# A change to a kernel

A Trainium2 kernel in raw Bass. Each change is traced through the code before it is run; then its result is given, and at the end why.

## The inputs

From the reference program:

~~~python
D_MODEL = 1024
BATCH = 1
SEQ = 512
DEPTH = 2
GRID_W = 64
N_MEM = 256
EPS = 1e-6
POOL_WIDTH = D_MODEL // 2
POOL_GROUPS = 4
POOL_GROUP_W = POOL_WIDTH // POOL_GROUPS
POOL_WINDOWS = (2, 4, 8, 16)
MLA_HEADS = 8
MLA_NOPE = 64
MLA_ROPE = 32
MLA_V = 64
MLA_QK = MLA_NOPE + MLA_ROPE
Q_LORA = D_MODEL // 4
KV_LORA = D_MODEL // 8
ROPE_THETA = 10000.0
Q_BLOCK = 128
W_IN_EVEN = POOL_WIDTH + Q_LORA + KV_LORA + MLA_ROPE
MIX_EVEN = POOL_WIDTH + MLA_HEADS * MLA_V
NA_HEADS = 16
NA_HEAD_DIM = 64
NA_KH = 8
NA_KW = 16
NA_WIDTH = NA_HEADS * NA_HEAD_DIM
MEM_HEADS = 4
MEM_HEAD_DIM = D_MODEL // MEM_HEADS
D_FF = 4 * D_MODEL
CTX_LEN = 256
N_RET_HEADS = 4
RET_HEAD_DIM = 128
N_GLA_HEADS = 4
GLA_KEY_DIM = 64
GLA_VAL_DIM = 128
GLA_GATE_RANK = 16
GLA_GATE_NORM = 16.0
D_FF_2 = 4 * D_MODEL
CHUNK = 64
ROPE_BASE = 10000.0
LN2 = 0.6931471805599453
RET_W = N_RET_HEADS * RET_HEAD_DIM
GLA_K = N_GLA_HEADS * GLA_KEY_DIM
GLA_V = N_GLA_HEADS * GLA_VAL_DIM
MIX_W = RET_W + GLA_V
def setup_inputs(seed=0):
    out = dict(first_inputs(seed))
    for name, value in second_inputs(seed + 1).items():
        if name != "x":
            out[name + "_2"] = value
    return out
def setup_inputs(seed=0):
    import zlib
    import numpy as np
    out = dict(_drawn_inputs(seed))
    spreads = {}
    factors = {'mix_norm_g': 4.163,
     'xattn_norm_g': 8.0,
     'mem_q_g': 8.0,
     'mem_tok_norm_g': 8.0,
     'mem_k_g': 8.0,
     'pool_scale': 4.696,
     'q_lora_g': 8.0,
     'kv_lora_g': 8.0,
     'mla_q_g': 8.0,
     'mla_k_g': 8.0,
     'na_q_g': 8.0,
     'na_k_g': 8.0,
     'na_rpb': 7.082,
     'ctx_2': 2.776,
     'norm1_g_2': 8.0,
     'gla_gate_b_2': 8.0,
     'gla_norm_g_2': 28.604,
     'norm2_g_2': 8.0,
     'final_g_2': 7.203}
    for name, (base, spread) in spreads.items():
        noise = np.random.default_rng([zlib.crc32(name.encode()), seed]).standard_normal(out[name].shape)
        drawn = base * np.exp(spread * noise) if base else spread * noise
        out[name] = jnp.asarray(drawn.astype(out[name].dtype))
    for name, factor in factors.items():
        out[name] = (out[name] * factor).astype(out[name].dtype)
    return out
~~~

## The kernel

This version passes the check below. Parts that the changes do not touch are left out, as marked.

~~~python
from contextlib import ExitStack
import concourse.bass as bass
import numpy as np
from concourse import mybir
F = mybir.dt.float32
R = mybir.dt.float32r
ALU = mybir.AluOpType
ACT = mybir.ActivationFunctionType
AX = mybir.AxisListType.X
EPS = 1e-6
S, C, D = 512, 256, 1024
NEG = -1.0e30
# ... lines 13 to 29 left out
class Engine:
    def __init__(self, sem):
        self.sem, self.n, self.queue, self.seen = sem, 0, [], {}
    def wait(self, *tokens):
        for t in tokens:
# ... lines 35 to 39 left out
            sem, value = t
            if self.seen.get(id(sem), 0) < value:
                self.seen[id(sem)] = value
                self.queue.append((None, sem, value))
    def __call__(self, fn, *tokens, inc=True):
        self.wait(*tokens)
        self.queue.append((fn, self.sem if inc else None, 1))
        if inc:
            self.n += 1
            return (self.sem, self.n)
        return None
    def last(self):
        return (self.sem, self.n)
    def emit(self, eng):
        for fn, sem, value in self.queue:
            if fn is None:
                eng.wait_ge(sem, value)
            else:
                ins = fn(eng)
# ... lines 59 to 66 stand in the diff
        self.queue.append((lambda e, d=dst, s=src: e.dma_start(d, s), sem, 16))
        self.count[id(sem)] = self.count.get(id(sem), 0) + 16
        return (sem, self.count[id(sem)])
class Ring:
    def __init__(self, bufs):
        self.bufs, self.free, self.i = bufs, [[] for _ in bufs], -1
    def next(self):
        self.i = (self.i + 1) % len(self.bufs)
        return self.i, self.bufs[self.i], self.free[self.i]
# ... lines 76 to 79 left out
def program(nc, A, out):
    def mark(n):
        MARKS.append((n, sum(1 for q in pe.queue if q[0] is not None)))
    ctx = ExitStack()
    def sem(name):
        return ctx.enter_context(nc.semaphore(name))
    s_pe, s_act, s_dve = sem("s_pe"), sem("s_act"), sem("s_dve")
    s_stg = [sem("s_stg0"), sem("s_stg1")]
    s_out = sem("s_out")
    s_bias = [sem("s_bias0"), sem("s_bias1")]
# ... lines 90 to 96 stand in the diff
    def place(shape, dt=F, offset=None):
        names[0] += 1
        n = int(np.prod(shape[1:])) * 4
        if offset is None:
            offset, at[0] = at[0], at[0] + (n + 31) // 32 * 32
        assert offset + n <= end, (shape, offset, n, end)
        return nc.alloc_sbuf_tensor_at(f"t{names[0]}", shape, dt, offset=offset)
    class Area:
        def __init__(self, base):
            self.at = base
        def __call__(self, shape, dt=F):
# ... lines 108 to 110 left out
    X = place([128, 8, S])
    Y = place([128, 4096])
    CX = Y[:, 0:2048].rearrange("p (k t) -> p k t", k=8)
    memK = Y[:, 0:2048].rearrange("p (k t) -> p k t", k=8)
    memV = Y[:, 2048:4096].rearrange("p (i n) -> p i n", i=2)
    STG = [place([128, 2048]) for _ in range(2)]
# ... lines 117 to 119 left out
    MOD = [place([128, 48, 2]) for _ in range(2)]
    GM = place([128, 4, 8])
    SC = place([128, 16, 2])
    SIL = place([128, 8, 2])
    LG = place([128, 48])
    SQ = Ring([place([128, S]) for _ in range(2)])
    RS = Ring([place([128, S]) for _ in range(2)])
    TMP = Ring([place([128, S]) for _ in range(2)])
    ST4 = Ring([place([128, 4]) for _ in range(8)])
    DYN = at[0]
    HRoff = DYN
    HR = place([128, 2, 8, S + C], R, DYN)
    D1 = DYN + 2 * 8 * (S + C) * 4
    D1S = DYN + 2 * 8 * S * 4
    print("DYN", DYN, "left", end - DYN)
    P = [ctx.enter_context(nc.psum_tensor(f"ps{i}", [128, 512], F)) for i in range(8)]
    bf = [[] for _ in range(8)]
    def cst(name, rows_=128, cols=None):
        o = COFF[name]
        w = dict(CSTS)[name] if cols is None else cols
        return CST[0:rows_, o:o + w]
    def vec(name, i=0, n=1, rows_=128):
        o = VOFF[name] + i
# ... lines 143 to 149 stand in the diff
    groups = [0]
    def load(dst, src, *tokens, s=None, new=False):
        if new:
            groups[0] += 1
            misc["group"] = sem(f"s_load{groups[0]}")
        return sp.load(misc["group"] if s is None else s, dst, src, *tokens)
    plan = []
    def p_cols(name, w, c0s):
        for c0 in c0s:
            plan.append((rows(w)[:, :, c0:c0 + 256], 8, 256))
    def p_ff(w1, w2):
        def one(lst):
            for b in lst:
                plan.append(b)
# ... lines 164 to 166 left out
            one([(rows(w2)[:, 4 * j:4 * j + 4, 512 * b:512 * b + 512], 4, 512) for b in range(2)])
        f1(0)
        for j in range(8):
            if j < 7:
                f1(j + 1)
            f2(j)
    q4 = [0, 256, 512, 768]
# ... lines 174 to 180 stand in the diff
            p_cols("out", A["w_out_o"][0], q4)
        p_cols("mq", A["w_mem_q"][l], q4)
        p_cols("mo", A["w_mem_o"][l], q4)
        p_ff(A["w_ff1"][l], A["w_ff2"][l])
    for l in range(2):
        p_cols("ret", A["w_in_2"][l], range(0, 2048, 256))
        p_cols("gla", A["w_in_2"][l], [2048, 2304, 2560, 2816, 3072, 3328, 3360])
        p_cols("out", A["w_out_2"][l], q4)
        p_ff(A["w_mlp1_2"][l], A["w_mlp2_2"][l])
    class Stream:
        def __init__(self):
            self.dmas, self.convs, self.takes = 0, 0, 0
            self.held = None
            self.landed, self.freed, self.ready = {}, {}, {}
            self.done = {}
        def pump(self, limit):
            while True:
                moved = False
                i = self.dmas
                if i < len(plan) and (i < 2 or i - 2 in self.freed):
                    src, kc, n = plan[i]
                    dst = STG[i % 2][:, 0:kc * n].rearrange("p (k n) -> p k n", k=kc)
# ... lines 203 to 206 left out
                if c < len(plan) and c <= limit and c in self.landed and (c < 2 or c - 2 in self.done):
                    i = c
                    st, hl = STG[i % 2], HL[c % 2]
                    ready = []
# ... lines 211 to 234 left out
    W = Stream()
    def mm(o, l, r, start, stop, *tokens, inc=False):
        return pe(lambda e: e.matmul(o, l, r, start=start, stop=stop, skip_group_check=True), *tokens, inc=inc)
    def tr(o, i, *tokens, inc=False, n=128):
        return pe(lambda e: e.transpose(o, i, cst("ident", n, n)), *tokens, inc=inc)
    def a_fn(o, i, f, *tokens, **kw):
        return act(lambda e: e.activation(o, i, f, **kw), *tokens)
    def exp_ln_tables():
        act.queue.append((lambda e: e.preload_act_table_set("natural_log_exp_and_others"), None, 0))
    def d_tt(o, a, b, op, *tokens):
        return dve(lambda e: e.tensor_tensor(o, a, b, op), *tokens)
    def d_ts(o, a, s1, s2, op0, op1, *tokens):
        return dve(lambda e: e.tensor_scalar(o, a, s1, s2, op0, op1), *tokens) if op1 is not None else \
            dve(lambda e: e.tensor_scalar(o, a, s1, None, op0), *tokens)
    def d_stt(o, a, s1, b, op0, op1, *tokens):
        return dve(lambda e: e.scalar_tensor_tensor(out=o, in0=a, scalar=s1, in1=b, op0=op0, op1=op1), *tokens)
# ... lines 251 to 257 left out
        i, buf, free = RS.next()
# ... lines 259 to 266 left out
    def sumsq(srcs, ones_, bank, off, n, rows_, tokens):
        o = P[bank][0:rows_, off:off + n]
        for j, s_ in enumerate(srcs):
            i, sq, free = SQ.next()
            t = a_fn(sq[0:rows_, 0:n], s_, ACT.Square, free, tokens)
            last = j == len(srcs) - 1
            t = mm(o, ones_, sq[0:rows_, 0:n], j == 0, last, t, bf[bank] if j == 0 else None, inc=True)
            SQ.free[i] = [t]
        return o, t
    def norm_to_hr(src, n, t0, gain, shift, tx, outs=None, ss=None, th=None):
# ... lines 277 to 282 left out
        i, r, t1, t3 = rstd(o, n, 1.0 / D, 128, t)
        bf[bk] = [t1]
        th = [[] for _ in range(8)] if th is None else th
        for k in range(8):
# ... lines 287 to 290 left out
            j, tb, free = TMP.next()
            v = tb[:, 0:n]
            t = d_stt(v, src[:, k, :], gain(k), r, ALU.mult, ALU.mult, t3, free, tx)
            last = t
# ... lines 295 to 299 left out
        RS.free[i] = [t if outs is not None else last]
        return th
    pending, gathered = [], {}
    def gather(seg, src, n, tok):
        ring = (SQ, TMP)[seg]
        i, b, free = ring.next()
        t = a_fn(b[:, 0:n], src, ACT.Square, tok, free)
        ring.free[i] = [t]
        pending.append((seg, b[:, 0:n], n, ring, i, t))
    def flush_gathered():
        for (seg, v, n, ring, i, t) in pending:
            k, _ = gathered.get(seg, (0, None))
            t = mm(P[6 + seg][:, 0:n], cst("ones"), v, k == 0, k == 7, t, bf[6 + seg] if k == 0 else None, inc=True)
            ring.free[i] = [t]
            gathered[seg] = (k + 1, t)
        pending.clear()
    def taken(seg):
        flush_gathered()
# ... lines 318 to 323 stand in the diff
        if keep:
            W.held = (wv, tw)
        tiles = list(range(ncols // 128)) if tiles is None else tiles
        kc = len(kcs)
        lastt = None
        pairs = [tiles[i:i + 2] for i in range(0, len(tiles), 2)]
        held = []
        for pr in pairs:
            base = 3 * setno[0]
            setno[0] ^= 1
            for mi, m in enumerate(pr):
                c0 = m if tiles is not None and isinstance(m, tuple) else 128 * m
                c0 = m[0] if isinstance(m, tuple) else 128 * m
                views = []
                for (t0, n) in segs:
                    if n == 512:
                        views.append((P[base + mi][:, :], t0, n, base + mi))
                    else:
                        views.append((P[base + 2][:, 256 * mi:256 * mi + 256], t0, n, base + 2))
                first = True
                for kk in range(kc):
                    pe.wait(th[kcs[kk]])
                    for (a, b) in ((0, 0), (0, 1), (1, 0)):
                        lastk = kk == kc - 1 and (a, b) == (1, 0)
                        for vi, (pv, t0, n, bk) in enumerate(views):
                            t = mm(pv, wv[a][:, kk, c0:c0 + 128], xr[:, b, kcs[kk], t0:t0 + n],
                                   first, lastk, tw if first else None,
                                   bf[bk] if first and (n == 512 or mi == 0) else None,
                                   inc=lastk and vi == len(views) - 1)
# ... lines 353 to 358 stand in the diff
            cf = []
            for (m, views, t) in held:
                if len(segs) > 1 or segs[0][1] != 512:
                    t = lastt
                reads = evac(m0 + m if not isinstance(m, tuple) else m[1],
                             [(pv, t0, n) for (pv, t0, n, bk) in views], t)
                for (pv, t0, n, bk), rt in zip(views, reads):
                    if n == 512:
                        bf[bk] = [rt]
                    else:
                        cf.append((bk, rt))
            for bk in {b for b, _ in cf}:
                bf[bk] = [rt for b, rt in cf if b == bk]
            held = []
    def lin_tok(toks, evac, th, cb):
        wv, tw = W.held or W.take()
# ... lines 375 to 378 left out
        for ti, i in enumerate(toks):
            bk = base + ti // 2
            pv = P[bk][:, 256 * (ti % 2):256 * (ti % 2) + 256]
            first = True
            for kk in range(8):
                pe.wait(th[kk])
                for (a, b) in ((0, 0), (0, 1), (1, 0)):
                    lastk = kk == 7 and (a, b) == (1, 0)
                    t = mm(pv, cur["HR"][:, b, kk, 128 * i:128 * i + 128], wv[a][:, kk, :], first, lastk,
                           tw if first else None,
# ... lines 389 to 394 stand in the diff
            ends[bk] = t
        for (i, pv, t, bk) in held:
            t = ends[bk]
            got.setdefault(bk, []).append(evac(i, pv, t, cb))
        for bk, l in got.items():
            bf[bk] = l
    tog = [0]
    def cp(o, i, *tokens, scale=None, who=None):
        tog[0] ^= 1
        if tog[0] if who is None else who:
            if scale is not None:
                return a_fn(o, i, ACT.Copy, *tokens, scale=scale)
            return a_fn(o, i, ACT.Copy, *tokens)
        if scale is not None:
# ... lines 409 to 416 stand in the diff
            if b < 24:
                dst = self.bufs[b % 2][:, :].rearrange("p (k n) -> p k n", k=8)
                self.landed[b] = pl.load(s_ada[b % 2], dst, rows(A["ada_w_2"][self.l])[:, :, 256 * b:256 * b + 256],
# ... lines 420 to 446 stand in the diff
        def f1(j):
            i, hid, free = HID.next()
            done = [[] for _ in range(4)]
            def evac(m, views, t):
                rd = []
                for (pv, t0, n) in views:
                    x, tb, fr = TMP.next()
                    v = tb[:, 0:n]
                    u = a_fn(v, pv, ACT.Relu, t, fr)
                    rd.append(u)
                    u = d_tt(v, v, v, ALU.mult, u)
                    w = split(hid[:, 0, m, t0:t0 + n], hid[:, 1, m, t0:t0 + n], v, u, free)
# ... lines 459 to 461 left out
            for b in range(2):
                lin_block(cur["HR"], list(range(8)), segs, evac, 256, th, m0=2 * b)
                raws()
            slots[j] = (i, hid, done)
        def f2(j):
            i, hid, done = slots[j]
            for b in range(2):
                lin_block(hid, list(range(4)), segs, upd(j == 7), 512, done, m0=4 * b)
                HID.free[i] = [pe.last()]
                raws()
        f1(0)
        for j in range(8):
# ... lines 474 to 492 stand in the diff
                if bias is not None:
                    bt, bw = bias(h, qt)
                    t = d_stt(s_.rearrange("p (a b) -> p a b", b=64), o.rearrange("p (a b) -> p a b", b=64), scale,
                              bt, ALU.mult, ALU.add, t, bw, sfree, stf)
                    bf[bk] = [t]
                    t = dve(lambda e, a=st[:, 0:1], b=s_: e.tensor_reduce(a, b, AX, ALU.max), t)
                    t = d_ts(st[:, 1:2], st[:, 0:1], -1.0, None, ALU.mult, None, t)
                    t = a_fn(s_, s_, ACT.Exp, t, bias=st[:, 1:2], scale=1.0, accum_out=st[:, 2:3])
                else:
                    t = dve(lambda e, a=st[:, 0:1], b=o: e.tensor_reduce(a, b, AX, ALU.max), t, stf)
                    t = d_ts(st[:, 1:2], st[:, 0:1], -scale, None, ALU.mult, None, t)
                    t = a_fn(s_, o, ACT.Exp, t, sfree, bias=st[:, 1:2], scale=scale, accum_out=st[:, 2:3])
                    bf[bk] = [t]
                t = dve(lambda e, a=st[:, 3:4], b=st[:, 2:3]: e.reciprocal(a, b), t)
                t = d_ts(s_, s_, st[:, 3:4], None, ALU.mult, None, t)
# ... lines 508 to 513 stand in the diff
                for kt in range(kts):
                    t = tr(P[2 + kt][:, 128 * qt:128 * qt + 128], sb[:, qt, 128 * kt:128 * kt + 128],
                           nrm[qt], bf[2 + kt] if qt == 0 else None, inc=qt == 3)
            SB.free[si] = [t]
            pi, ptb, pfree = PT.next()
            ev = []
            for kt in range(kts):
                u = cp(ptb[:, kt, :], P[2 + kt][:, :], t, pfree)
                bf[2 + kt] = [u]
                ev.append(u)
            hp[h] = (pi, ptb, ev)
        def pv(h):
            pi, ptb, ev = hp[h]
            for m in range(vm):
                bk = 6 + (h + m) % 2
                r0, r1, dst, k = outp(h, m)
                for kt in range(kts):
                    t = mm(P[bk][r0:r1, :], vw(h, kt, m), ptb[:, kt, :], kt == 0, kt == kts - 1, ev[kt],
                           bf[bk] if kt == 0 else None, inc=kt == kts - 1)
                u = out_split(dst, k, r0, r1, P[bk][r0:r1, :], t)
                bf[bk] = u
                th[k] += u
# ... lines 536 to 557 stand in the diff
        j, tb, fr = TMP.next()
        v = tb[0:rows_, 0:n]
        t1 = d_tt(v, o, sin, ALU.mult, t, fr, tok)
        bf[bank] = [t1]
        t2 = d_tt(x, x, cos, ALU.mult, t)
        t3 = d_tt(x, x, v, ALU.add, t1, t2)
        TMP.free[j] = [t3]
        return t3
    def add_x(segs_dst, scale=None):
        def update(last):
            def evac(m, views, t):
                rd = []
                for si, (pv, t0, n) in enumerate(views):
                    dst = segs_dst[si][:, m, :]
# ... lines 572 to 582 left out
    lat = [(0, S)]
# ... lines 584 to 587 left out
    ar = Area(D1)
# ... lines 589 to 597 left out
    def transpose_in(tiles, dst):
        n = 128 * len(tiles)
        ts = []
# ... lines 601 to 611 left out
    misc["sil"] = a_fn(SIL[:, :, :], vec("cvec", 0, 16).rearrange("p (k c) -> p k c", c=2), ACT.Silu)
    exp_ln_tables()
    dc = vec("decay", 0, 16)
    t = a_fn(LG[:, 0:16], dc, ACT.Exp)
    t1 = d_ts(LG[:, 16:32], LG[:, 0:16], -1.0, 1.0, ALU.mult, ALU.add, t)
    t2 = a_fn(LG[:, 32:48], LG[:, 16:32], ACT.Ln, t1)
    t = d_stt(LG[:, 0:16], LG[:, 16:32], -1.0, LG[:, 0:16], ALU.add, ALU.add, t1)
    t = dve(lambda e: e.reciprocal(LG[:, 16:32], LG[:, 16:32]), t, t2)
    t = d_tt(LG[:, 0:16], LG[:, 0:16], LG[:, 16:32], ALU.mult, t)
    t = d_tt(LG[:, 0:16], LG[:, 32:48], LG[:, 0:16], ALU.subtract, t, t2)
    for l in range(2):
        t = d_ts(LG[:, 8 * l + 4:8 * l + 8], LG[:, 8 * l + 4:8 * l + 8], -1.0, None, ALU.mult, None, t)
# ... lines 624 to 633 stand in the diff
    def ev_v(i, pv, t, cb):
        u = cp(memV[:, i - 4, 256 * cb:256 * cb + 256], pv, t, who=cb % 2)
        memt.append(u)
# ... lines 637 to 645 stand in the diff
        th = norm_to_hr(X, S, 0, lambda k: vec("mix_g0", k), None, xt[0])
        ar = Area(D1S)
        M = ar([128, 2, 8, S], R)
        CQ = ar([128, 2, S])
        CKV = ar([128, S])
        KR = ar([128, S])
        U = ar([128, S + 32])
        U2 = ar([128, S + 32])
        INV = ar([128, 4, S])
        PW = ar([128, 4, 128])
        WQ = ar([128, 2, 768])
        WKV = ar([128, 1024])
        tw = load(INV[:, :, :], A["poolinv"], new=True)
        tw = load(PW[:, :, :], A["pool_w"][0].rearrange("g c d -> c g d"))
        tw = load(WQ[:, :, :], rows(A["w_uq"][0]))
        tw = load(WKV[:, :], A["w_ukv"][0])
# ... lines 662 to 668 stand in the diff
                cp_ = d_cp(U[:, 16:16 + S], pv, t, busy[0])
                a, b = U, U2
                lo, hi = 8, 8 + S + 15
                t1 = d_tt(b[:, lo:hi], a[:, lo - 1:hi - 1], a[:, lo:hi], ALU.add, cp_)
                a, b = b, a
                step = 1
                for _ in range(m):
                    lo, hi = lo + step, hi - step
                    if step == 4:
                        lo, hi = 16, 16 + S
                    t1 = d_tt(b[:, lo:hi], a[:, lo - step:hi - step], a[:, lo + step:hi + step], ALU.add, t1)
# ... lines 680 to 711 stand in the diff
        SN = a2([96, S])
        SB = Ring([a2([128, 4, S]) for _ in range(2)])
        V = a3([128, 4, 512])
        QK = Ring([a2([96, 2, S]), a3([96, 2, S])])
        PT = Ring([a2([128, 4, S]), ar([128, 4, S])])
        WKVh = WKV[:, :].rearrange("p (h n) -> p h n", n=128)
# ... lines 718 to 757 stand in the diff
            self.a, self.top, self.b = a, top, b
        def __call__(self, shape, dt=F):
            n = int(np.prod(shape[1:])) * 4
            return self.a(shape, dt) if self.a.at + n <= self.top else self.b(shape, dt)
    def neighbourhood():
        barrier()
        HR = cur["HR"]
        th = norm_to_hr(X, S, 0, lambda k: vec("mix_g1", k), None, xt[0], ss=taken(0))
        ar = Area(D1S)
        M = place([128, 2, 8, S], R, ar.at)
# ... lines 768 to 778 stand in the diff
        def evv(i, pv, t, cb):
# ... lines 780 to 789 stand in the diff
        PT = Ring([a2([128, 4, S]) for _ in range(2)])
        BT = Ring([a2([128, 16, 64]) for _ in range(2)])
        t_b = [misc["bounce"]]
        bt = {}
        def biasof(h):
            if h not in bt:
                i, b, free = BT.next()
                g = A["bounce"]
                for half in range(2):
                    base = 128 + 64 * 465 * h + 15 - 31 * half
                    src = bass.AP(g.tensor, base, [[464, 64], [31, 16], [1, 64]])
                    t = load(b[64 * half:64 * half + 64, :, :], src, free, t_b, s=s_bias[i])
# ... lines 802 to 805 left out
        def bias(h, qt):
# ... lines 807 to 811 left out
        def scores(h, qt):
            a, b = hp(h)
            return [(Q[a:b, h // 2, 128 * qt:128 * qt + 128], K[a:b, h // 2, :])]
        t2 = softmax_attention(16, 512, SB, PT, scores, 0.125, bias,
                               lambda h, kt, m: V[:, kt, 64 * h:64 * h + 64], 1, lambda h: nt[h // 2],
                               lambda h, m: (*hp(h), M, h // 2))
        return M, t2
    def mem_attention(l):
        barrier()
        HR = cur["HR"]
        th = norm_to_hr(X, S, 0, lambda k: vec(f"xat_g{l}", k), None, xt[0], ss=taken(0))
        ar = Area(D1S)
        Q = ar([128, 8, S])
        SB = Ring([ar([128, 4, 256]) for _ in range(2)])
        PT = Ring([ar([128, 2, S]) for _ in range(2)])
        tqs = []
# ... lines 828 to 846 stand in the diff
            lin_block(xr, list(range(8)), segs, upd(True), 256, th, m0=2 * b)
        xt[0] = [dve.last()]
    def out_split(dst, k, r0, r1, src, tok):
        t = a_fn(dst[r0:r1, 0, k, 0:S], src, ACT.Copy, tok)
        return [t, d_tt(dst[r0:r1, 1, k, 0:S], src, dst[r0:r1, 0, k, 0:S].bitcast(F), ALU.subtract, t)]
    ZB = place([128, 128], F, D1 + 60000)
# ... lines 853 to 855 left out
    t = load(A["bounce"][0:128].rearrange("(a n) -> a n", a=1), ZB[0:1, :], tz, s=s_bounce)
    t = load(A["bounce"][128 + n_rpb:256 + n_rpb].rearrange("(a n) -> a n", a=1), ZB[0:1, :], tz, s=s_bounce)
# ... lines 858 to 866 left out
        xr, th = pool_and_mla() if l == 0 else neighbourhood()
# ... lines 868 to 870 left out
        xr, th = mem_attention(l)
# ... lines 872 to 875 left out
        th = norm_to_hr(X, S, 0, lambda k: vec(f"ff_g{l}", k), None, xt[0], ss=taken(0))
        feed_forward(lat, th, add_x([X]), ada=l)
# ... lines 878 to 881 left out
    ar = Area(D1)
# ... lines 883 to 896 left out
        th = norm_to_hr(X, S, 0, lambda k: GM[:, 0, k:k + 1], lambda k: MOD[l][:, o + k, 0:1], [t, xt[0]],
                        ss=taken(0))
# ... lines 899 to 902 left out
    def hybrid(l, need_ctx):
        T = S + C
        mark('B2proj_ret')
        barrier()
        th = norm_mod(l, 0, f"n1_g{l}", True)
        ar = Area(D1)
        MR = ar([128, 4, T])
        Q = ar([128, 4, T])
        K = ar([128, 4, T])
# ... lines 912 to 928 stand in the diff
            def ev(m, views, t):
                return [a_fn(dst[:, m - off, t0:t0 + n], pv, ACT.Silu, t) for (pv, t0, n) in views]
            return ev
        def ev_v(dst, scale=None):
            def ev(i, pv, t, cb):
                return cp(dst[:, i, 256 * cb:256 * cb + 256], pv, t, who=i // 2 % 2)
            return ev
        for b in range(2):
            lin_block(HR, list(range(8)), segs_q, ev_qk, 256, th, m0=2 * b)
        for b in range(2, 4):
            lin_block(HR, list(range(8)), both, ev_qk, 256, th, m0=2 * b)
        for b in range(2):
            lin_tok(list(range(6)), ev_v(V), th, b)
# ... lines 942 to 953 stand in the diff
            for (bk, pv, t0, n) in views:
                j, tb, fr = TMP.next()
                v = tb[:, 0:n]
                t = a_fn(v, pv, ACT.Copy, o_t, fr)
                bf[bk] = [t]
                if is_ret:
                    o = P[7][:, 0:n]
                    t2 = mm(o, cst("ones"), v, True, True, t, bf[7], inc=True)
                    t = d_stt(v, o, -1.0 / 128, v, ALU.mult, ALU.add, t2)
                    bf[7] = [t]
                o, t2 = sumsq([v], cst("ones"), 6, 0, n, 128, [t])
                i, r, t1, t3 = rstd(o, n, 1.0 / 128, 128, t2)
# ... lines 966 to 974 left out
        for h in range(4):
# ... lines 976 to 979 left out
            def key_tile(i, q0, n, first, last, obank, ocols):
# ... lines 981 to 983 left out
                j, a, fr = SQ.next()
# ... lines 985 to 1010 left out
        ar = Area(D1 + 4 * T * 4)
# ... lines 1012 to 1030 left out
        lin_block(HR, list(range(8)), segs_q, ev_gqk, 256, th, m0=0)
        lin_block(HR, list(range(8)), both, ev_gqk, 256, th, m0=2, keep=True)
# ... lines 1033 to 1038 left out
        lin_block(HR, list(range(8)), both, ev_d, 256, th, tiles=[(128, 0)])
# ... lines 1040 to 1045 left out
        G = a2([128, 6, 256])
        QD = a2([128, 2, T])
# ... lines 1048 to 1171 left out
        th = [[] for _ in range(8)]
# ... lines 1173 to 1181 left out
        th = norm_mod(l, 1, f"n2_g{l}", need_ctx)
# ... lines 1183 to 1188 left out
    ar = Area(D1)
    XN = ar([128, 8, S])
    OT = [ar([128, D]) for _ in range(4)]
    tn = norm_to_hr(X, S, 0, lambda k: vec("fin_g", k), None, xt[0], outs=XN, ss=taken(0))
    for i in range(4):
        ev = []
# ... lines 1195 to 1204 left out
    sp.wait(t_o)
# ... lines 1206 to 1253 left out
    fr = (f4(10000.0) ** (-np.arange(16, dtype=f4) / f4(16))).astype(f4)
# ... lines 1255 to 1259 left out
    fr = (f4(10000.0) ** (-np.arange(32, dtype=f4) / f4(32))).astype(f4)
    row, cl = (np.arange(S) // 64).astype(f4), (np.arange(S) % 64).astype(f4)
    ar = (row[None, :] * fr[:, None]).astype(f4).astype(np.float64)
# ... lines 1263 to 1283 left out
    two = {"mix_g": "mix_norm_g", "xat_g": "xattn_norm_g", "ff_g": "ff_norm_g", "mq_g": "mem_q_g",
           "n1_g": "norm1_g_2", "n2_g": "norm2_g_2", "gla_g": "gla_norm_g_2", "ada_b": "ada_b_2"}
# ... lines 1286 to 1307 left out
def build(nc, arrays):
    A = {n: nc.dram_tensor(f"in_{n}", x.shape, F, kind="ExternalInput").ap() for n, x in arrays.items()}
    A["bounce"] = nc.dram_tensor("bounce", (16 * 64 * 465 + 256,), F).ap()
# ... lines 1311 to 1320 left out
~~~

## The check

Each version is built for the chip and then run in the instruction-level simulator with its race detector on. The run must end, and the outputs must be finite and agree with the reference within bounds. A version can fail by a data race, a semaphore race, a deadlock, NaN or inf, wrong values, a read of memory that it has not written, or a refusal by the build. The simulator fills memory that was never written with NaN and refuses most reads of bytes that still belong to an earlier tile.

## Change 1, to the kernel above

~~~diff
--- before.py
+++ after.py
@@ -59,8 +59,8 @@
                 if sem is not None:
                     ins.then_inc(sem, value)
 class Loader(Engine):
-    def __init__(self):
-        super().__init__(None)
+    def __init__(self, sem=None):
+        super().__init__(sem)
         self.count = {}
     def load(self, sem, dst, src, *tokens):
         self.wait(*tokens)
@@ -90,7 +90,7 @@
     s_bounce = sem("s_bounce")
     s_ada = [sem("s_ada0"), sem("s_ada1")]
     pe, act, dve = Engine(s_pe), Engine(s_act), Engine(s_dve)
-    sp, pl = Loader(), Loader()
+    sp, pl = Loader(), Loader(sem("s_pool"))
     at = [16512]
     end = 229344
     names = [0]
@@ -143,7 +143,7 @@
         return VEC[0:rows_, o:o + n]
     cur = {"HR": HR}
     def barrier(*engines):
-        every = [e.last() for e in (pe, act, dve) if e.n]
+        every = [e.last() for e in (pe, act, dve, pl) if e.n]
         for e in engines or (pe, act, dve, sp, pl):
             e.wait(*every)
     misc = {}
@@ -174,7 +174,7 @@
     p_cols("kv", A["w_mem_kv"], range(0, 2048, 256))
     for l in range(2):
         if l == 0:
-            p_cols("in", A["w_in_e"][0], [0, 256, 512, 672])
+            p_cols("in", A["w_in_e"][0], [672, 512, 0, 256])
             p_cols("out", A["w_out_e"][0], q4)
         else:
             p_cols("qkv", A["w_qkv_o"][0], range(0, 3072, 256))
@@ -318,6 +318,20 @@
         k, t = gathered.pop(seg)
         assert k == 8
         return 6 + seg, P[6 + seg][:, 0:(S, C)[seg]], t
+    side = []
+    def tick():
+        while side:
+            try:
+                next(side[0])
+                return
+            except StopIteration:
+                side.pop(0)
+    def finish_side(g=None):
+        while side and (g is None or g in side):
+            tick()
+    def later(g):
+        side.append(g)
+        return g
     setno = [0]
     def lin_block(xr, kcs, segs, evac, ncols, th, tiles=None, m0=0, keep=False):
         wv, tw = W.held or W.take()
@@ -353,6 +367,7 @@
                         first = False
                 lastt = t
                 held.append((m, views, t))
+                tick()
             if pr is pairs[-1] and not keep:
                 W.give(lastt)
             flush_gathered()
@@ -389,6 +404,8 @@
                            bf[bk] if first and ti % 2 == 0 else None, inc=lastk)
                     first = False
             held.append((i, pv, t, bk))
+            if ti % 2:
+                tick()
         W.give(t)
         got, ends = {}, {}
         for (i, pv, t, bk) in held:
@@ -409,8 +426,9 @@
             return d_ts(o, i, scale, None, ALU.mult, None, *tokens)
         return d_cp(o, i, *tokens)
     class Modulation:
-        def __init__(self, l, bufs):
+        def __init__(self, l, bufs, accs):
             self.l, self.bufs, self.at, self.landed, self.freed = l, bufs, 0, {}, {}
+            self.accs = accs
             self.load(0)
             self.load(1)
         def load(self, b):
@@ -420,27 +438,44 @@
                                          self.freed.get(b - 2))
         def step(self):
             b, l = self.at, self.l
-            if b == 24:
+            if b > 24:
                 return
             self.at += 1
-            wv = self.bufs[b % 2][:, :].rearrange("p (k n) -> p k n", k=8)
-            for m in range(2):
-                o = P[7][:, 2 * m:2 * m + 2]
+            if b > 0:
+                i, acc, t = self.acc
+                for m in range(2):
+                    for c in range(2):
+                        t = mm(P[7][:, 2 * m + c:2 * m + c + 1], acc[:, c, 128 * m:128 * m + 128],
+                               cst("ones", 128, 1), True, True, t, bf[7] if m == 0 and c == 0 else None,
+                               inc=m == 1 and c == 1) or t
+                self.accs.free[i] = [t]
+                for m in range(2):
+                    k = 2 * (b - 1) + m
+                    u = d_ts(MOD[l][:, k, :], P[7][:, 2 * m:2 * m + 2], vec(f"ada_b{l}", k), None, ALU.add, None, t)
+                bf[7] = [u]
+            if b < 24:
+                wv = self.bufs[b % 2][:, :].rearrange("p (k n) -> p k n", k=8)
+                i, acc, free = self.accs.next()
+                ts = [None, None]
                 for kk in range(8):
-                    t = mm(o, wv[:, kk, 128 * m:128 * m + 128], SIL[:, kk, :], kk == 0, kk == 7,
-                           self.landed[b], misc["sil"], bf[7] if kk == 0 and m == 0 else None, inc=kk == 7)
-            self.freed[b] = t
-            self.load(b + 2)
-            for m in range(2):
-                k = 2 * b + m
-                u = d_ts(MOD[l][:, k, :], P[7][:, 2 * m:2 * m + 2], vec(f"ada_b{l}", k), None, ALU.add, None, t)
-            bf[7] = [u]
+                    for c in range(2):
+                        x, o, w = SIL[:, kk, c:c + 1], acc[:, c, :], wv[:, kk, :]
+                        if kk == 0:
+                            ts[c] = pl(lambda e, x=x, o=o, w=w: e.tensor_scalar(o, w, x, None, ALU.mult),
+                                       self.landed[b], misc["sil"], free)
+                        else:
+                            ts[c] = pl(lambda e, x=x, o=o, w=w: e.scalar_tensor_tensor(
+                                out=o, in0=w, scalar=x, in1=o, op0=ALU.mult, op1=ALU.add), ts[c])
+                self.acc = (i, acc, ts[1])
+                self.freed[b] = ts[1]
+                self.load(b + 2)
     def feed_forward(segs, th, upd, ada=None):
         T = S + C if ada is None else S
         ar = Area(DYN + 2 * 8 * T * 4)
         HID = Ring([ar([128, 2, 4, T], R) for _ in range(2)])
         slots = {}
-        mod = None if ada is None else Modulation(ada, [ar([128, 2048]) for _ in range(2)])
+        mod = None if ada is None else Modulation(ada, [ar([128, 2048]) for _ in range(2)],
+                                                     Ring([ar([128, 2, 256]) for _ in range(2)]))
         def raws():
             if mod is not None:
                 mod.step()
@@ -474,19 +509,20 @@
             if j < 7:
                 f1(j + 1)
             f2(j)
-    def softmax_attention(nh, nk, SB, PT, scores, scale, bias, vw, vm, done_in, outp):
+    def softmax_attention(nh, nk, SB, PT, scores, scale, bias, vw, vm, done_in, outp, release=None):
         kts = nk // 128
         th = [[] for _ in range(8)]
         hs, hp = {}, {}
         def sc(h):
             si, sb, sfree = SB.next()
+            ready = done_in(h)
             nrm = []
             for qt in range(4):
                 bk = qt % 2
                 o = P[bk][:, 0:nk]
                 prs = scores(h, qt)
                 for x, (l, r) in enumerate(prs):
-                    t = mm(o, l, r, x == 0, x == len(prs) - 1, done_in(h), bf[bk] if x == 0 else None,
+                    t = mm(o, l, r, x == 0, x == len(prs) - 1, ready, bf[bk] if x == 0 else None,
                            inc=x == len(prs) - 1)
                 k, st, stf = ST4.next()
                 s_ = sb[:, qt, :]
@@ -508,6 +544,8 @@
                 ST4.free[k] = [t]
                 nrm.append(t)
             hs[h] = (si, sb, nrm)
+            if release is not None:
+                release(h, pe.last())
         def tp(h):
             si, sb, nrm = hs[h]
             for qt in range(4):
@@ -536,22 +574,31 @@
                 PT.free[pi] = [t]
         sc(0)
         for h in range(nh):
+            tick()
             if h + 1 < nh:
                 sc(h + 1)
+            tick()
             if h:
                 pv(h - 1)
             tp(h)
+            tick()
         pv(nh - 1)
         return th
-    def head_norm(srcs, n, ones_, inv_n, rows_, gains, dsts, tok, bank=6):
-        o, t = sumsq(srcs, ones_, bank, 0, n, rows_, tok)
+    def head_norm(srcs, n, ones_, inv_n, rows_, gains, dsts, tok, res, bank=6):
+        sq = []
+        for s_ in srcs:
+            i, b, free = SQ.next()
+            sq.append((i, b[0:rows_, 0:n], a_fn(b[0:rows_, 0:n], s_, ACT.Square, free, tok)))
+        yield
+        o = P[bank][0:rows_, 0:n]
+        for j, (i, b, t) in enumerate(sq):
+            t = mm(o, ones_, b, j == 0, j == len(sq) - 1, t, bf[bank] if j == 0 else None, inc=True)
+            SQ.free[i] = [t]
         i, r, t1, t3 = rstd(o, n, inv_n, rows_, t)
         bf[bank] = [t1]
-        res = []
         for s_, g, d_ in zip(srcs, gains, dsts):
             res.append(d_stt(d_, s_, g, r, ALU.mult, ALU.mult, t3, tok))
         RS.free[i] = [res[-1]]
-        return res
     def rotate(x, n, perm, rows_, cos, sin, tok, bank=7):
         o = P[bank][0:rows_, 0:n]
         t = mm(o, perm, x, True, True, tok, bf[bank], inc=True)
@@ -624,10 +671,14 @@
     misc["lg"] = t
     mark('memkv')
     th = norm_to_hr(MT, C, S, lambda k: vec("mt_g", k), None, tm)
-    memt = []
+    memt, memn = [], []
     def ev_k(m, views, t):
         u = d_cp(memK[:, m, :], views[0][0], t)
         memt.append(u)
+        if m % 2:
+            v = [memK[:, m - 1 + j, :] for j in range(2)]
+            later(head_norm(v, C, cst("ones"), 1.0 / 256, 128, [vec("mk_g", 0), vec("mk_g", 1)], v, memt[m - 1:m + 1],
+                            memn, bank=6))
         return [u]
     for b in range(4):
         lin_block(HR, list(range(8)), [(S, C)], ev_k, 256, th, m0=2 * b)
@@ -637,9 +688,7 @@
         return u
     for b in range(4):
         lin_tok([4, 5], ev_v, th, b)
-    for h in range(4):
-        v = [memK[:, 2 * h + j, :] for j in range(2)]
-        memt += head_norm(v, C, cst("ones"), 1.0 / 256, 128, [vec("mk_g", 0), vec("mk_g", 1)], v, memt[:8])
+    finish_side()
     def pool_and_mla():
         barrier()
         HR = cur["HR"]
@@ -662,7 +711,17 @@
         z = dve(lambda e: e.memset(U[:, :], 0.0))
         z = dve(lambda e: e.memset(U2[:, :], 0.0))
         busy = [z]
-        got, mt = {}, {}
+        got, mt, gens = {}, {}, {}
+        tq, tkv = [], []
+        def mix(m, x, tb, t1):
+            yield
+            o = P[6 + m % 2][:, :]
+            t2 = mm(o, PW[:, m, :], tb[:, :], True, True, t1, tw, bf[6 + m % 2], inc=True)
+            TMP.free[x] = [t2]
+            t3 = a_fn(M[:, 0, m, :], o, ACT.Copy, t2, scale=vec("pool_s", m))
+            t3 = d_stt(M[:, 1, m, :], o, vec("pool_s", m), M[:, 0, m, :].bitcast(F), ALU.mult, ALU.subtract, t3)
+            bf[6 + m % 2] = [t3]
+            mt[m] = [t3]
         def ev(m, views, t):
             pv = views[0][0]
             if m < 4:
@@ -680,32 +739,30 @@
                     a, b = b, a
                     step *= 2
                 t1 = d_tt(b[:, 16:16 + S], a[:, 16:16 + S], INV[:, m, :], ALU.mult, t1, tw)
-                t1 = d_tt(b[:, 16:16 + S], b[:, 16:16 + S], pv, ALU.subtract, t1)
-                rd = t1
-                o = P[7][:, :]
-                t2 = mm(o, PW[:, m, :], b[:, 16:16 + S], True, True, t1, tw, bf[7], inc=True)
-                t3 = a_fn(M[:, 0, m, :], o, ACT.Copy, t2, scale=vec("pool_s", m))
-                t3 = d_stt(M[:, 1, m, :], o, vec("pool_s", m), M[:, 0, m, :].bitcast(F), ALU.mult, ALU.subtract, t3)
-                bf[7] = [t3]
-                mt[m] = [t3]
-                z1 = dve(lambda e: e.memset(U[:, :], 0.0), t3)
-                z1 = dve(lambda e: e.memset(U2[:, :], 0.0), z1)
-                busy[0] = z1
-                return [rd]
+                if m > 1:
+                    finish_side(gens[m - 2])
+                x, tb, fr = TMP.next()
+                t1 = d_tt(tb[:, :], b[:, 16:16 + S], pv, ALU.subtract, t1, fr)
+                z1 = dve(lambda e: e.memset(U[:, :], 0.0), t1)
+                busy[0] = dve(lambda e: e.memset(U2[:, :], 0.0), z1)
+                gens[m] = later(mix(m, x, tb, t1))
+                return [t1]
             if m < 6:
                 got[m] = d_cp(CQ[:, m - 4, :], pv, t)
+                if m == 5:
+                    v = [CQ[:, 0, :], CQ[:, 1, :]]
+                    later(head_norm(v, S, cst("ones"), 1.0 / 256, 128, [vec("ql_g", 0), vec("ql_g", 1)], v,
+                                    [got[4], got[5]], tq, bank=6))
             elif m == 6:
                 got[m] = d_cp(CKV[:, :], pv, t)
+                later(head_norm([CKV[:, :]], S, cst("ones"), 1.0 / 128, 128, [vec("kvl_g", 0)], [CKV[:, :]],
+                                [got[6]], tkv, bank=7))
             else:
                 got[m] = a_fn(KR[64:96, :], pv[96:128, :], ACT.Copy, t)
             return [got[m]]
-        for b in range(3):
+        lin_block(HR, list(range(8)), lat, ev, 256, th, tiles=[(96, 6), (128, 7)])
+        for b in (2, 0, 1):
             lin_block(HR, list(range(8)), lat, ev, 256, th, m0=2 * b)
-        lin_block(HR, list(range(8)), lat, ev, 256, th, tiles=[(96, 6), (128, 7)])
-        v = [CQ[:, 0, :], CQ[:, 1, :]]
-        tq = head_norm(v, S, cst("ones"), 1.0 / 256, 128, [vec("ql_g", 0), vec("ql_g", 1)], v, [got[4], got[5]])
-        v = [CKV[:, :]]
-        tkv = head_norm(v, S, cst("ones"), 1.0 / 128, 128, [vec("kvl_g", 0)], v, [got[6]])
         barrier(act, dve, sp)
         a2, a3 = Area(HRoff), Area(D1S + 2 * 16384 + 8192)
         CS = a2([96, S])
@@ -718,40 +775,56 @@
         tr_ = load(CS[:, :], A["cos96"], new=True)
         tr_ = load(SN[:, :], A["sin96"])
         tv = []
+        qk, preps = {}, {}
+        def prep(h):
+            i, b, free = QK.next()
+            x = [b[:, 0, :], b[:, 1, :]]
+            ones_ = cst("ones", 96, 96)
+            for kk in range(2):
+                t = mm(P[6][0:96, :], WQ[:, kk, 96 * h:96 * h + 96], CQ[:, kk, :], kk == 0, kk == 1,
+                       bf[6] if kk == 0 else None, tq, inc=kk == 1)
+            u0 = a_fn(x[0], P[6][0:96, :], ACT.Copy, t, free)
+            bf[6] = [u0]
+            t = mm(P[7][0:64, :], WKVh[:, h, 0:64], CKV[:, :], True, True, bf[7], tkv, inc=True)
+            u1 = a_fn(x[1][64:96, :], KR[64:96, :], ACT.Copy, free)
+            u1 = a_fn(x[1][0:64, :], P[7][0:64, :], ACT.Copy, t, free)
+            bf[7] = [u1]
+            res = [[], []]
+            two = [head_norm([x[a]], S, ones_, 1.0 / 96, 96, [vec(("mlaq_g", "mlak_g")[a], 0, 1, 96)], [x[a]],
+                             [(u0, u1)[a]], res[a], bank=6 + a) for a in range(2)]
+            for g in two:
+                next(g)
+            yield
+            for g in two:
+                for _ in g:
+                    pass
+            yield
+            done = [rotate(x[a], S, cst("perm96", 96, 96), 96, CS[:, :], SN[:, :], res[a] + [tr_], bank=6 + a)
+                    for a in range(2)]
+            qk[h] = (i, x[0], x[1], done)
+        preps[0] = later(prep(0))
+        tick()
         for i in range(4):
             t = mm(P[i][:, :].rearrange("p (h n) -> p h n", n=64), CKV[:, 128 * i:128 * i + 128], WKVh[:, :, 64:128],
                    True, True, bf[i], tkv, inc=True)
             u = cp(V[:, i, :], P[i][:, :], t)
             bf[i] = [u]
             tv.append(u)
-        qk = {}
-        def prep(h):
-            i, b, free = QK.next()
-            q, k = b[:, 0, :], b[:, 1, :]
-            for kk in range(2):
-                t = mm(P[4][0:96, :], WQ[:, kk, 96 * h:96 * h + 96], CQ[:, kk, :], kk == 0, kk == 1,
-                       bf[4] if kk == 0 else None, tq, inc=kk == 1)
-            t = a_fn(q, P[4][0:96, :], ACT.Copy, t, free)
-            bf[4] = [t]
-            t = head_norm([q], S, cst("ones", 96, 96), 1.0 / 96, 96, [vec("mlaq_g", 0, 1, 96)], [q], [t])
-            tq_ = rotate(q, S, cst("perm96", 96, 96), 96, CS[:, :], SN[:, :], t + [tr_])
-            t = mm(P[5][0:64, :], WKVh[:, h, 0:64], CKV[:, :], True, True, bf[5], tkv, inc=True)
-            t = a_fn(k[0:64, :], P[5][0:64, :], ACT.Copy, t, free)
-            bf[5] = [t]
-            u = a_fn(k[64:96, :], KR[64:96, :], ACT.Copy, free)
-            t = head_norm([k], S, cst("ones", 96, 96), 1.0 / 96, 96, [vec("mlak_g", 0, 1, 96)], [k], [t, u])
-            tk_ = rotate(k, S, cst("perm96", 96, 96), 96, CS[:, :], SN[:, :], t + [tr_])
-            qk[h] = (i, q, k, [tq_, tk_])
+        tick()
+        preps[1] = later(prep(1))
         def scores(h, qt):
-            if h not in qk:
-                prep(h)
             i, q, k, t = qk[h]
-            QK.free[i] = [(s_pe, pe.n + 4 - qt)]
             return [(q[:, 128 * qt:128 * qt + 128], k[:, :])]
+        def release(h, t):
+            QK.free[qk[h][0]] = [t]
+            if h + 2 < 8:
+                preps[h + 2] = later(prep(h + 2))
+        def ready(h):
+            finish_side(preps[h])
+            return tv + qk[h][3]
         t2 = softmax_attention(8, 512, SB, PT, scores, 96 ** -0.5, None,
-                               lambda h, kt, m: V[:, kt, 64 * h:64 * h + 64], 1,
-                               lambda h: (prep(h) if h not in qk else None, tv + qk[h][3])[1],
-                               lambda h, m: (64 * (h % 2), 64 * (h % 2) + 64, M, 4 + h // 2))
+                               lambda h, kt, m: V[:, kt, 64 * h:64 * h + 64], 1, ready,
+                               lambda h, m: (64 * (h % 2), 64 * (h % 2) + 64, M, 4 + h // 2), release)
         return M, [mt[k] if k < 4 else t2[k] for k in range(8)]
     class AreaPair:
         def __init__(self, a, top, b):
@@ -768,11 +841,12 @@
         Q = ar([128, 8, S])
         K = ar([128, 8, S])
         V = ar([128, 4, D])
-        tqk, nt = [], [[] for _ in range(8)]
+        gens, nt = {}, [[] for _ in range(8)]
         def ev(m, views, t):
             dst = (Q if m < 8 else K)[:, m % 8, :]
             u = cp(dst, views[0][0], t)
-            tqk.append(u)
+            gens[m] = later(head_norm([dst], S, cst("blk64"), 1.0 / 64, 128, [vec("naq_g" if m < 8 else "nak_g")],
+                                      [dst], [u], nt[m % 8], bank=6 + m % 2))
             return [u]
         for b in range(8):
             lin_block(HR, list(range(8)), lat, ev, 256, th, m0=2 * b)
@@ -780,10 +854,7 @@
             return cp(V[:, i, 256 * cb:256 * cb + 256], pv, t, who=i // 2 % 2)
         for b in range(4):
             lin_tok(list(range(4)), evv, th, b)
-        for m in range(16):
-            v = [(Q if m < 8 else K)[:, m % 8, :]]
-            nt[m % 8] += head_norm(v, S, cst("blk64"), 1.0 / 64, 128, [vec("naq_g" if m < 8 else "nak_g")], v,
-                                   [tqk[m]], bank=6 + m % 2)
+        finish_side()
         barrier(act, dve, sp)
         a2 = AreaPair(Area(HRoff), HRoff + 32768, ar)
         SB = Ring([a2([128, 4, S]) for _ in range(2)])
@@ -828,19 +899,24 @@
         def ev(m, views, t):
             u = cp(Q[:, m, :], views[0][0], t)
             tqs.append(u)
+            if m % 2:
+                h = m // 2
+                v = [Q[:, 2 * h + j, :] for j in range(2)]
+                gens[h] = later(head_norm(v, S, cst("ones"), 1.0 / 256, 128,
+                                          [vec(f"mq_g{l}", 0), vec(f"mq_g{l}", 1)], v, tqs[2 * h:2 * h + 2],
+                                          tn[h], bank=6 + h % 2))
             return [u]
+        tn, gens = [[] for _ in range(4)], {}
         for b in range(4):
             lin_block(HR, list(range(8)), lat, ev, 256, th, m0=2 * b)
-        tn = []
-        for h in range(4):
-            v = [Q[:, 2 * h + j, :] for j in range(2)]
-            tn.append(head_norm(v, S, cst("ones"), 1.0 / 256, 128, [vec(f"mq_g{l}", 0), vec(f"mq_g{l}", 1)], v,
-                                tqs[2 * h:2 * h + 2], bank=6 + h % 2))
+        def ready(h):
+            finish_side(gens[h])
+            return [tn[h], memt, memn]
         t2 = softmax_attention(4, 256, SB, PT,
                                lambda h, qt: [(Q[:, 2 * h + j, 128 * qt:128 * qt + 128], memK[:, 2 * h + j, :])
                                               for j in range(2)],
                                1.0 / 16, None, lambda h, kt, m: memV[:, kt, 256 * h + 128 * m:256 * h + 128 * m + 128],
-                               2, lambda h: [tn[h], memt], lambda h, m: (0, 128, HR, 2 * h + m))
+                               2, ready, lambda h, m: (0, 128, HR, 2 * h + m))
         return HR, t2
     def project_out(xr, segs, th, upd):
         for b in range(4):
@@ -912,17 +988,24 @@
         V = ar([128, 6, 512])
         CT = ar([128, XR])
         DR = ar([128, XR])
-        tq, tk = {}, {}
         segs_q = both if need_ctx else lat
+        t_r = load(CT[:, 0:S], A["cos2d"], new=True)
+        t_r = load(CT[:, S:2 * S], A["sin2d"])
+        t_d = load(DR[:, :], A["drel"], new=True)
+        def turned(x, t, bank):
+            yield
+            rotate(x, S, cst("perm2d"), 128, CT[:, 0:S], CT[:, S:2 * S], [t, t_r], bank=bank)
         def ev_qk(m, views, t):
             rd = []
             for (pv, t0, n) in views:
                 if m < 4:
                     u = a_fn(Q[:, m, t0:t0 + n], pv, ACT.Copy, t, scale=128 ** -0.5)
-                    tq.setdefault(m, []).append(u)
+                    x = Q[:, m, 0:S]
                 else:
                     u = d_cp(K[:, m - 4, t0:t0 + n], pv, t)
-                    tk.setdefault(m - 4, []).append(u)
+                    x = K[:, m - 4, 0:S]
+                if t0 == 0:
+                    later(turned(x, u, 6 + m % 2))
                 rd.append(u)
             return rd
         def ev_gate(dst, off):
@@ -942,12 +1025,7 @@
         for b in range(2):
             lin_block(HR, list(range(8)), segs_q, ev_gate(MR, 0), 256, th, m0=2 * b)
         exp_ln_tables()
-        t_r = load(CT[:, 0:S], A["cos2d"], new=True)
-        t_r = load(CT[:, S:2 * S], A["sin2d"])
-        t_d = load(DR[:, :], A["drel"], new=True)
-        for m in range(4):
-            rotate(Q[:, m, 0:S], S, cst("perm2d"), 128, CT[:, 0:S], CT[:, S:2 * S], tq[m] + [t_r], bank=6)
-            rotate(K[:, m, 0:S], S, cst("perm2d"), 128, CT[:, 0:S], CT[:, S:2 * S], tk[m] + [t_r], bank=7)
+        finish_side()
         barrier()
         dve.wait(t_d)
         def finish(h, o_t, views, is_ret, dst):
~~~

### Trace

1. Hunks, in order.
   - `Loader` takes a semaphore; `pl` gets `s_pool`; `barrier` adds `pl`.
   - Plan "in" becomes `[672, 512, 0, 256]`.
   - `side`, `tick`, `finish_side`, `later` are added, with ticks in `lin_block` and `lin_tok`.
   - `Modulation` multiplies on GpSimd into `accs`, then PE sums into `P[7]`.
   - `softmax_attention` calls `done_in` once, gains `release`, and ticks.
   - `head_norm` becomes a generator with one yield (SQ, RS, banks 6 and 7).
   - memkv norms are deferred; pool mixing goes through TMP and `mix`; MLA `prep` becomes a generator on banks 6 and 7.
   - neighbourhood, mem and hybrid work is deferred; the CT and DR loads move earlier.

2. `s_pool`. `Engine.__call__` adds one per GpSimd compute, while `load` increments the DMA semaphore passed to it. So `pl.n` counts exactly the increments of `s_pool`, and value n means that all n instructions completed. The Trainium skill's GPSIMD page says a Pool instruction completes once all eight cores do and its writes have landed. In `step` the accumulation also waits on `ts[c]`, so consecutive updates of one `acc` half are ordered.

3. Modulation trips.
   - b=0: the first branch is skipped; `tensor_scalar` writes `acc[:, c, :]` for kk=0, then 14 `scalar_tensor_tensor` instructions follow. `freed[0] = ts[1]`, the last of 16, so a wait on it covers both halves, and `load(2)` waits for it.
   - b=1: PE waits for that token, writes columns 0 to 3 of `P[7]`, and sets `accs.free[0]`. GpSimd then takes slot 1.
   - b=2: slot 1 is summed and slot 0 reused with its free token.
   - b=24: only the sum runs, with k = 46, 47.

   `f1` and `f2` call `raws` 16 times each, 32 in all, and 25 are needed. That leaves no missing MOD column.

4. Does the sum equal the old product? `acc[p, c, j]` is the sum over kk of `w[p, kk, j] * SIL[p, kk, c]`; the matmul with a [128,1] column of "ones" sums over p. Elsewhere `cst("ones")` is scaled by `inv_n` separately, so it is one. Each of the four matmuls has start and stop set on its own column. The skill's PSUM page says `first_mm` clears bits and not data, so the earlier columns survive. `d_ts` waits on the fourth matmul.

5. Legality and space. All GpSimd operands are SBUF fp32: `SIL` is a [128,1] scalar, and the buffers and `acc` have 256 columns. No PSUM operand appears. Whether GpSimd takes `scalar_tensor_tensor` is not stated by the Trainium skill; nothing printed contradicts it. Accs start at D1S+32768+16384 and add 4096 bytes, ending at D1S+53248, inside what neighbourhood takes from D1S (M, Q, K, V and BT together reach D1S+57344). That region was last used before `mem_attention`, whose own area ends at 32768, and its `barrier()` makes `pl` wait. Later phases wait for `pl.last()`.

6. SQ is held across a yield, and its free list is updated only in the second half. Can another `SQ.next()` hit a live slot? `tick` advances only `side[0]`, so a second generator starts after the first has finished. `prep` opens two norms with one slot each and finishes both before yielding again. The other users, `sumsq` and `gather`, run in norms, projections and feed-forward. Side is emptied before these: memkv and neighbourhood call `finish_side()`, hybrid too, and the attentions finish their last generator by `ready` at the latest. No stale slot is handed out.

7. Pool block order. The plan gives 672 first, matching tiles (96,6), columns 768–895, and (128,7), whose rows 96–127 are 896–927; then b = 2, 0, 1. Queue by hand:
   - Block one: CKV's norm is queued.
   - Block b=2: two ticks complete it, so `tkv` is filled; m=5 queues CQ's norm.
   - Block b=0: two ticks finish that, filling `tq`; mix0 and mix1 are queued.
   - Block b=1: mix0 is entered, then finished, and mix1 entered. At m=2 mix0 is gone; at m=3 `finish_side(gens[1])` runs mix1 and enters mix2.

   TMP slots for m=2 and m=3 therefore carry the free tokens set by mix0 and mix1. mix2 and mix3 outlive `barrier(act, dve, sp)`.

8. Do mix2 and mix3 read something overwritten after the barrier? From D1S: M ends at 32768, CQ 36864, CKV 38912, KR 40960, U 43136, U2 45312, INV 53504, PW 55552. `a3` starts at 40960 and takes 8192+4096, ending at 53248. PW begins at 53504, 256 bytes above. TMP and M are outside `a2`. `tb` is read by PE with token t1, and `TMP.free` is set before `rotate` can take the slot, since prep0 stands behind mix3 in FIFO order. The overlap question closes on 53248 < 53504.

9. MLA preps. First tick: mix2 finishes, mix3 enters. The V loop uses the already filled `tkv`. Second tick: mix3 finishes, prep0 runs its first phase. `ready(0)` drives prep0 to the end. WQ and WKV: mix0's matmul already waited for `tw` on PE. QK slot 0 for prep2: `release(0, pe.last())` sets the free token before prep2 is queued, and qt=3's matmul increments. For h=6 and h=7 `h + 2 < 8` fails; the queue is already empty at `ready(7)`.

10. Banks 6 and 7 are shared by `pv`, `prep`, `mix` and norms. Each phase waits on `bf` at its first matmul and sets `bf` to its last reader before yielding: `bf[6] = [u0]`, `bf[7] = [u1]`, `bf[bank] = [t1]`. `pv` runs without a tick inside. A multi-call gather in P[6] only happens with side empty. So no accumulation is interrupted.

11. Other deferred work. `memt[m - 1:m + 1]` is sliced while memt holds only K tokens; `ready` adds `memn`. Neighbourhood fills `nt` by reference, finished before attention. In mem, `tn` and `gens` exist before `lin_block` runs `ev`. Hybrid's `turned` waits on the copy's token and `t_r`; `finish_side()` and `barrier()` precede the consumers. CT and DR are loaded after the opening `barrier()`, which includes `sp`, into their own Area pieces. XR is in a left-out line, but both old and new loads fill the same slices.

12. Deadlock: every token names an instruction already queued when it is waited on, and the old forward token `(s_pe, pe.n + 4 - qt)` is removed. Queue order is therefore a valid execution order, GpSimd included.

13. Weighing. No fault was followed to a failure. The riskiest new accesses are mix2 and mix3 after the barrier, closed by PW lying above 53248, and the held SQ slots, closed by FIFO `tick`. Left-out bodies of `rstd` and `lin_tok`, and acceptance of the GpSimd fused operation, remain as residue. The forecast is a pass.

Verdict before the run: it passes the check (chance of passing: 80 in 100).

### Result

The version was refused by the build.

~~~text
ValueError: I-29651: Engine Pool is invalid for TensorScalarPtr instruction. Must be DVE. A scalar_tensor_tensor runs only on the Vector engine (DVE), and the compiler refuses the program. Use nc.vector.scalar_tensor_tensor
  line 1299, in program: @block.gpsimd
  line 1301, in _: pl.emit(e)
  line 58, in emit: ins = fn(eng)
  line 467, in <lambda>: ts[c] = pl(lambda e, x=x, o=o, w=w: e.scalar_tensor_tensor(
~~~

## Trying a fix

The message refuses a `scalar_tensor_tensor` in the `@block.gpsimd` block: Engine Pool is invalid for its TensorScalarPtr instruction. Step 5 of the trace named this operation and left its acceptance open. Line 467 is the `kk > 0` branch in `Modulation.step`, which change 1 moved onto `pl`. The `tensor_scalar` for `kk == 0` stands earlier in the queue and was emitted without complaint, for both values of `c`. This repair keeps the accumulation on GpSimd without the fused form: a product into scratch, then an add. The scratch needs its own bytes and both orderings: add after product, next product after the last add. Widening each `accs` buffer from two rows to four supplies that. The other `scalar_tensor_tensor`, in `d_stt`, runs on `dve`, so no second printed place has the slip.

~~~diff
--- before.py
+++ after.py
@@ -465,6 +465,7 @@
                                        self.landed[b], misc["sil"], free)
                         else:
-                            ts[c] = pl(lambda e, x=x, o=o, w=w: e.scalar_tensor_tensor(
-                                out=o, in0=w, scalar=x, in1=o, op0=ALU.mult, op1=ALU.add), ts[c])
+                            s = acc[:, 2 + c, :]
+                            u = pl(lambda e, x=x, s=s, w=w: e.tensor_scalar(s, w, x, None, ALU.mult), ts[c])
+                            ts[c] = pl(lambda e, o=o, s=s: e.tensor_tensor(o, o, s, ALU.add), u)
                 self.acc = (i, acc, ts[1])
                 self.freed[b] = ts[1]
@@ -476,5 +477,5 @@
         slots = {}
         mod = None if ada is None else Modulation(ada, [ar([128, 2048]) for _ in range(2)],
-                                                     Ring([ar([128, 2, 256]) for _ in range(2)]))
+                                                     Ring([ar([128, 4, 256]) for _ in range(2)]))
         def raws():
             if mod is not None:
~~~

Both remaining GpSimd forms are separate: the `tensor_scalar` already emitted and a plain `tensor_tensor` on SBUF. Each step now issues 2 + 28 = 30 instructions, the last being the add behind `ts[1]`, so `freed` and `self.acc` still cover everything. The two buffers take 8192 bytes, ending at D1S + 57344, which is also where neighbourhood's use ends. The main risk is a fault in the deferred work that the refusal hid; a pass is likelier than not. Chance of passing: 74 in 100.

The patched version passed the check.

The run confirms that the build accepts `tensor_scalar` and `tensor_tensor` on GpSimd here, and that the split accumulation passes; the patched version was not run on a chip. The patch cures the fault and keeps the offload. It gives up the fused form, with 28 instructions in place of 14 per step, and 4096 more bytes. The `c == 1` product, the last printed use of `w`, could instead be written over `w`, which would spare half the scratch.

## Why change 1 failed

The rule that decides the case comes from the message: a `scalar_tensor_tensor` runs only on the Vector engine. It holds whatever the operands' memory, dtype and order, so the SBUF operands and the waits between updates could not make the instruction legal.

Before the change, the printed code issued this form only through `d_stt` on `dve`, the product with `SIL` was a matmul on the PE, and the printed uses of `pl` were loads and waits.

On a chip. The build refuses this version, so no program exists and nothing reaches a chip.

The trace in hindsight. Step 5 went wrong. It reached the right instruction, found its acceptance on GpSimd unconfirmed, and took the lack of a contradiction as enough. Step 13 left the point as residue and still forecast a pass.

That printed code was a warning: a compute opcode that is new to a queue is an unproven pair of engine and opcode, and deserved to be ranked first. The Trainium skill's GPSIMD page names `tensor_tensor` among that engine's operations, and the patched version builds its add from it.

Step 6 names `sumsq` and `gather` as the other users of SQ and leaves out `key_tile`, which also calls `SQ.next()`. Its conclusion stands, since `key_tile` comes after hybrid's `finish_side()`.

To carry over. When a change moves an instruction to another engine, check that the engine accepts that very opcode, and count silence in the documentation as an open risk. Here `scalar_tensor_tensor` is accepted on the Vector engine only.
